# A change to a kernel

A Trainium2 kernel in raw Bass. Each change is traced through the code before it is run; then its result is given, and at the end why.

## The inputs

From the reference program:

~~~python
D_MODEL = 1024
BATCH = 1
SEQ = 512
DEPTH = 2
N_META = 16
CHUNK = 64
EPS = 1e-6
HG_HEADS = 4
HG_DIM = 128
HG_WIDTH = HG_HEADS * HG_DIM
RET_HEADS = 4
RET_DK = 32
RET_DV = 64
RET_QK_WIDTH = RET_HEADS * RET_DK
RET_V_WIDTH = RET_HEADS * RET_DV
ROPE_BASE = 10000.0
LRU_WIDTH = 256
LRU_BLOCKS = 4
LRU_BLOCK = LRU_WIDTH // LRU_BLOCKS
LRU_CONV = 4
LRU_C = 8.0
D_MIX = HG_WIDTH + RET_V_WIDTH + LRU_WIDTH
IN_SIZES = (HG_WIDTH, HG_WIDTH, HG_WIDTH, HG_WIDTH,
            RET_QK_WIDTH, RET_QK_WIDTH, RET_V_WIDTH, RET_V_WIDTH,
            LRU_WIDTH, LRU_WIDTH)
IN_COLS = sum(IN_SIZES)
IN_SPLITS = tuple(int(s) for s in np.cumsum(IN_SIZES)[:-1])
D_FF = 2816
FFN_CONV = 3
N_MIXERS = 2
N_ATTN_LAYERS = (DEPTH + 1) // 2
N_GMLP_LAYERS = DEPTH // 2
DIFF_HEADS = 8
DIFF_HEAD_DIM = D_MODEL // DIFF_HEADS // 2
DIFF_V_DIM = 2 * DIFF_HEAD_DIM
DIFF_QK_WIDTH = DIFF_HEADS * 2 * DIFF_HEAD_DIM
DIFF_V_WIDTH = DIFF_HEADS * DIFF_V_DIM
Q_BLOCK = 128
GMLP_GROUPS = 8
def setup_inputs(seed=0):
    out = dict(first_inputs(seed))
    for name, value in second_inputs(seed + 1).items():
        if name != "x":
            out[name + "_2"] = value
    return out
def setup_inputs(seed=0):
    import zlib
    import numpy as np
    out = dict(_drawn_inputs(seed))
    spreads = {}
    factors = {'lru_gate_a_b': 6.231, 'lru_gate_i_b': 4.59}
    for name, (base, spread) in spreads.items():
        noise = np.random.default_rng([zlib.crc32(name.encode()), seed]).standard_normal(out[name].shape)
        drawn = base * np.exp(spread * noise) if base else spread * noise
        out[name] = __import__('jax').numpy.asarray(drawn.astype(out[name].dtype))
    for name, factor in factors.items():
        out[name] = (out[name] * factor).astype(out[name].dtype)
    return out
~~~

## The kernel

This version passes the check below. Parts that the changes do not touch are left out, as marked.

~~~python
from contextlib import ExitStack
import numpy as np
import concourse.bass as bass
from concourse import mybir
F32 = mybir.dt.float32
F32R = mybir.dt.float32r
ALU = mybir.AluOpType
ACT = mybir.ActivationFunctionType
AX = mybir.AxisListType
ds = bass.ds
P = 128
D = 1024
KD = D // P
META, SEQ = 16, 512
T1 = META + SEQ
T2 = SEQ
# ... lines 17 to 19 left out
EPS, LN_EPS = 1e-6, 1e-5
TINY = 1e-30
ROOT_STEPS = 8
# ... lines 23 to 25 left out
HH, RH, RDK, RDV = 4, 4, 32, 64
AH, AD = 8, 64
# ... lines 28 to 31 left out
MIX_TILES = 26
CHUNKS = [(0, META)] + [(META + P * j, P) for j in range(SEQ // P)]
# ... lines 34 to 37 left out
TAPS = 4
def param_rows():
    rows = []
# ... lines 41 to 56 left out
ROWS = param_rows()
# ... lines 58 to 81 left out
    for (_, n), levels in zip((CHUNKS[0], CHUNKS[1]), (LEVELS[0], LEVELS[1][1:])):
        parts = [np.eye(P)[:, :n]]
# ... lines 84 to 93 left out
    for sign, scale in ((1, 1.0), (-1, RDK ** -0.5)):
# ... lines 95 to 102 left out
MIX_ORDER = [("prep", 0), ("slab", 12), ("slab", 13), ("heads", 0),
             ("prep", 1), ("slab", 14), ("slab", 15), ("slab", 16), ("heads", 1),
# ... lines 105 to 110 stand in the diff
        self.name, self.slabs, self.kc, self.source, self.base = name, slabs, kc, source, base
class Signal:
    def __init__(self, sem, events):
        self.sem = sem
        self.place = {e: n + 1 for n, e in enumerate(events)}
    def at(self, *event):
        return self.place[event]
def repeat(eng, start, stop, body):
    if stop - start == 1:
        body(start)
    elif stop > start:
        with eng.Fori(start, stop) as i:
            body(i)
def build(nc, a, out, upto=99):
    ctx = ExitStack()
    with ctx:
        def sb(name, cols, dt=F32):
            return ctx.enter_context(nc.sbuf_tensor(name, [P, cols], dt))
        def sem(name):
            return ctx.enter_context(nc.semaphore(name))
# ... lines 131 to 133 left out
        KC = HF
# ... lines 135 to 137 left out
        fresh = sb("fresh", 2 * T1)
        sqr = sb("sqr", 2 * T1)
        acc = sb("acc", T1)
# ... lines 141 to 146 stand in the diff
        sb("arena", left)
# ... lines 148 to 153 stand in the diff
            def sb(self, name, cols, dt=F32):
                t = nc.alloc_sbuf_tensor_at(f"{self.tag}_{name}", [P, cols], dt, offset=a0 + self.at)
                self.at += -(-cols * 4 // 32) * 32
                assert self.at <= left * 4, (self.tag, name, self.at, left * 4)
                return t
# ... lines 159 to 162 left out
        gatew = rt.sb("gatew", 8 * P)
        rg = Region("load")
# ... lines 165 to 167 left out
        rg = Region("mix")
        hg_gate = rg.sb("hg_gate", HH * T1)
        q = rg.sb("q", HH * T1)
        v = rg.sb("v", HH * T1)
        ret_gate = rg.sb("ret_gate", 2 * T1)
        lru_gate = rg.sb("lru_gate", 2 * T1)
        rq = rg.sb("rq", T1)
        rk = rg.sb("rk", T1)
        rv = rg.sb("rv", 2 * T1)
        XP = T1 + TAPS - 1
        lx = rg.sb("lx", 2 * XP)
        shared = rg.at
        logf = rg.sb("logf", HH * T1)
        kk = rg.sb("kk", HH * T1)
# ... lines 182 to 190 left out
# ... lines 191 to 202 stand in the diff
        lh = rg.sb("lh", 2 * T1)
        assert rg.at <= tables_at
        rg = Region("ffn")
# ... lines 206 to 212 left out
        rg = Region("att")
# ... lines 214 to 216 left out
        at = rg.sb("at", 2 * T2)
        avt = rg.sb("avt", 2 * T2)
        oa = rg.sb("oa", 2 * T2)
        stat = rg.sb("stat", 16)
        rg = Region("gm")
# ... lines 222 to 229 left out
        rg = Region("store")
        otok = rg.sb("otok", 4 * D)
        big = ctx.enter_context(nc.psum_tensor("big", [P, 2048], F32))
        misc = ctx.enter_context(nc.psum_tensor("misc", [P, 2048], F32))
        BANK = 512
# ... lines 235 to 285 left out
        norm_of, tile_of, fill_of = {}, {}, {}
# ... lines 287 to 312 left out
        par_in, tab_in, gatew_in, lam_in, ws_in = [sem(n) for n in ("par_in", "tab_in", "gatew_in", "lam_in", "ws_in")]
# ... lines 314 to 321 left out
        slab_done = sem("slab_done")
# ... lines 323 to 328 stand in the diff
        conv_step, silu_ready = sem("conv_step"), sem("silu_ready")
        prod_ready, hidh_ready, hid_ready = sem("prod_ready"), sem("hidh_ready"), sem("hid_ready")
        store_turned, store_copied, stored = sem("store_turned"), sem("store_copied"), sem("stored")
        L2 = range(2)
# ... lines 333 to 344 left out
        headout = Signal(sem("headout"), [(l, c, i) for l in L2 for c in CH for i in range(HH)])
        scored64 = Signal(sem("scored64"), [(l, c) for l in L2 for c in CH if c])
        p64_ready = Signal(sem("p64_ready"), [(l, c) for l in L2 for c in CH if c])
        upd_done = Signal(sem("upd_done"), [(l, c) for l in L2 for c in CH[:-1]])
        state_ready = Signal(sem("state_ready"), [(l, c) for l in L2 for c in CH[:-1]])
# ... lines 350 to 357 stand in the diff
        rvturned = Signal(sem("rvturned"), [(l,) for l in L2])
        rvtok_ready = Signal(sem("rvtok_ready"), [(l,) for l in L2])
        units = [(l, i, c) for l in L2 for i in range(RH) for c in CH]
        rscored = Signal(sem("rscored"), units)
        rdiag = Signal(sem("rdiag"), units)
        rrest = Signal(sem("rrest"), [u for u in units if u[2] < len(CHUNKS) - 1])
        rapplied = Signal(sem("rapplied"), units)
        pairs = [(l, p) for l in L2 for p in range(2)]
        ro_ready = Signal(sem("ro_ready"), pairs)
# ... lines 367 to 387 stand in the diff
        g_turned, g_tok, g_mixed, g_step = sem("g_turned"), sem("g_tok"), sem("g_mixed"), sem("g_step")
        def hc(k, T=T1):
            return h[:, ds(k * T1 + (T1 - T), T)]
        def c1(t, k, n=T1, off=0):
            return t[:, ds(k * T1 + off, n)]
        def c2(t, k, n=T2, off=0):
            return t[:, ds(k * T2 + off, n)]
        def pcol(name, l, k=0):
            c = COL[(name, l, k)]
            return par[:, c:c + 1]
        def pdyn(name, l, k):
            return par[:, ds(COL[(name, l, 0)] + k, 1)]
        def wide(ps, slot, T):
            at0 = slot * 1024 + (BANK - T1 // 2 if T == T1 else 0)
            return ps[:, at0:at0 + T]
        def parts(T):
            return [(0, T // 2), (T // 2, T // 2)] if T == T1 else [(0, T)]
        S_LB, S_OML, S_OMLS, S_SP, S_NSP, S_GQ, S_SUB, S_NLAM, S_TMP = 0, 8, 16, 24, 28, 32, 33, 34, 36
        def sm(c, n=1):
            return small[:, c:c + n]
# ... lines 408 to 480 left out
        def _(eng):
# ... lines 482 to 579 left out
            def mix(n, ph):
# ... lines 581 to 660 left out
                for what, x in MIX_ORDER:
                    if what == "slab":
                        tile(x)
                    elif what == "prep":
# ... lines 665 to 686 stand in the diff
                        eng.copy(rp[0:w, sl * T1 + w:sl * T1 + T1 - tk],
                                 misc[0:w, sl * 1024 + 496 + tk + w:sl * 1024 + 1024]).then_inc(rrest.sem, 1)
                for p in range(2):
                    eng.wait_ge(rapplied.sem, rapplied.at(l, 2 * p + 1, len(CHUNKS) - 1))
                    eng.copy(c1(ro, p), big[:, p * 1024 + 496:(p + 1) * 1024]).then_inc(ro_ready.sem, 1)
# ... lines 692 to 712 stand in the diff
            def attn(n, ph):
                win, wout = ph[2], ph[3]
                s0, t0, q0 = win.base, tile_of[n], fill_of[n]
# ... lines 716 to 732 left out
                def exps(u):
                    L = (u % 4 + 1) * P
# ... lines 735 to 768 left out
                for u in range(32):
# ... lines 770 to 772 left out
# ... lines 773 to 779 stand in the diff
                out_head(7)
                split_fresh(q0 + KD + 7, c1(xhigh, 7, T2))
                residual_squares(wout, n, t0 + 24, T2)
            def gmlp(n, ph):
                sv, su, so = ph[2:]
                t0, q0 = tile_of[n], fill_of[n]
# ... lines 786 to 794 left out
                def square(m):
                    eng.wait_ge(g_centred, m + 1)
                    if m >= 2:
                        eng.wait_ge(g_sum, 1 + NG + 1 + m - 1)
                    eng.activation(c1(sqr, m % 2, T2), c2(vv, m), ACT.Square).then_inc(g_sq, 1)
# ... lines 800 to 849 left out
        def _(eng):
# ... lines 851 to 909 left out
            link(eng.tensor_tensor(sm(S_NLAM), sm(S_TMP + 13), sm(S_TMP + 12), ALU.subtract))
            link(eng.tensor_scalar(sm(S_NLAM), sm(S_NLAM), LAM_INIT, None, ALU.subtract))
# ... lines 912 to 925 stand in the diff
                    ins.then_inc(root_step, 1)
                    eng.wait_ge(root_step, at + m + 1)
                step(0, eng.tensor_scalar(dst, src, eps, None, ALU.add))
                step(1, eng.tensor_scalar(bits, bits, -0.5, float(ROOT_BITS), ALU.mult, ALU.add))
                step(2, eng.scalar_tensor_tensor(out=t, in0=src, scalar=eps, in1=dst, op0=ALU.add, op1=ALU.mult))
                step(3, eng.tensor_tensor(t, t, dst, ALU.mult))
                step(4, eng.scalar_tensor_tensor(out=t, in0=t, scalar=ROOT_P, in1=t, op0=ALU.add, op1=ALU.mult))
                step(5, eng.scalar_tensor_tensor(out=dst, in0=t, scalar=ROOT_Q, in1=dst, op0=ALU.add, op1=ALU.mult))
                step(6, eng.scalar_tensor_tensor(out=t, in0=src, scalar=eps, in1=dst, op0=ALU.add, op1=ALU.mult))
                step(7, eng.scalar_tensor_tensor(out=t, in0=t, scalar=-0.5, in1=dst, op0=ALU.mult, op1=ALU.mult))
                eng.scalar_tensor_tensor(out=dst, in0=t, scalar=1.5, in1=dst, op0=ALU.add, op1=ALU.mult
                                         ).then_inc(done, 1)
                if ahead is None:
                    roots[0] += 1
            def give(q, write):
                if q >= 2:
                    eng.wait_ge(x_ready, q - 1)
                write(q % 2).then_inc(fresh_ready, 1)
            def split_low(q, high, low):
                eng.wait_ge(xhigh_ready, q + 1)
                n = high.shape[-1]
# ... lines 947 to 954 stand in the diff
# ... lines 955 to 1031 left out
            def mix(n, ph):
# ... lines 1033 to 1098 left out
                def heads(c):
# ... lines 1100 to 1109 left out
                    if c < len(CHUNKS) - 1:
# ... lines 1111 to 1113 left out
                        else:
# ... lines 1115 to 1120 left out
                            ins.then_inc(state_ready.sem, 1)
                eng.wait_ge(logf_ready.sem, logf_ready.at(l))
                for what, x in MIX_ORDER:
                    if what == "prep":
# ... lines 1125 to 1142 stand in the diff
                        split_low(qq + i - 1, c1(xhigh, i - 1), c1(xlow, i - 1))
                for x, (t, name) in enumerate(((rq, "q"), (rk, "k"))):
                    cos, sin = (rotary[:, (2 * x + y) * T1:(2 * x + y + 1) * T1] for y in range(2))
                    eng.wait_ge(rotated.sem, rotated.at(l, name))
                    if x:
                        eng.wait_ge(rope_step.sem, rope_step.at(l, "q", 2))
                    eng.tensor_tensor(rtmp[:, :], wide(misc, x, T1), sin, ALU.mult).then_inc(rope_step.sem, 1)
# ... lines 1150 to 1159 stand in the diff
                        eng.tensor_tensor(rp[0:w, sl * T1:sl * T1 + w],
                                          misc[0:w, sl * 1024 + 496 + tk:sl * 1024 + 496 + tk + w],
                                          square("causal", w, w), ALU.mult).then_inc(rdiag.sem, 1)
                for p in range(2):
# ... lines 1164 to 1206 stand in the diff
                residual(wout, n, t0 + MIX_TILES, T1)
            def attn(n, ph):
                win, wout = ph[2], ph[3]
                s0, t0, q0 = win.base, tile_of[n], fill_of[n]
                for x, gain in enumerate((sm(S_GQ), pcol("attn_k_norm_2", 0))):
                    def body(i):
                        for s in range(2):
                            k = 8 * x + 2 * i + s
# ... lines 1215 to 1221 stand in the diff
                    body(0)
                    repeat(eng, 1, 4, body)
                roots[0] += 16
                def maxima(u):
                    b = u % 4
                    L = (b + 1) * P
# ... lines 1228 to 1238 left out
                def combine(u):
                    L = (u % 4 + 1) * P
# ... lines 1241 to 1250 left out
                    A = c2(aa, sl, L)
                    eng.tensor_scalar(A, ex[:, sl * 1024 + 512:sl * 1024 + 512 + L], rec[:, 1:2], None, ALU.mult
                                      ).then_inc(astep, 1)
# ... lines 1254 to 1267 stand in the diff
                maxima(0)
                for u in range(32):
                    m, b = u // 4, u % 4
                    if u + 1 < 32:
# ... lines 1272 to 1280 stand in the diff
            def gmlp(n, ph):
                sv, su, so = ph[2:]
                t0, q0 = tile_of[n], fill_of[n]
# ... lines 1284 to 1362 left out
        def _(eng):
# ... lines 1364 to 1381 left out
            def plain_pair(st, tile0, i, T, xh=None, xl=None, before=None, width=T1):
                for s in range(2):
                    slab_ready(st.base + 2 * i + s)
                    slot_free(s, tile0 // 2 + i)
                    slab(s, st.kc, xh or xhigh, xl or xlow, T, s, width=width,
# ... lines 1387 to 1399 stand in the diff
                return mm
            eng.wait_ge(tab_in, 48)
            eng.wait_ge(par_in, 16 * len(par_loads))
            for n in range(NROW_TILES):
                rows = min(P, len(ROWS) - n * P)
# ... lines 1405 to 1430 left out
            def mix(n, ph):
# ... lines 1432 to 1514 left out
                for what, x in MIX_ORDER:
                    if what == "slab":
                        tile(x)
                    elif what == "heads":
# ... lines 1519 to 1532 stand in the diff
                        src = rv[:, p * T1 + tk:p * T1 + tk + w]
                        mm = eng.transpose(dst, src, ident) if w == P else eng.matmul(
                            dst, src, ident, start=True, stop=True)
                mm.then_inc(rvturned.sem, 1)
# ... lines 1537 to 1575 left out
                for p in range(2):
                    eng.wait_ge(ro_ready.sem, ro_ready.at(l, p))
# ... lines 1578 to 1594 stand in the diff
                win, wout = ph[2], ph[3]
                s0, t0, q0 = win.base, tile_of[n], fill_of[n]
                def ms(pair, s):
                    k = 2 * pair + s
                    eng.wait_ge(tile_out[s], t0 // 2 + pair + 1)
# ... lines 1600 to 1620 left out
                def score(u):
                    m, b = u // 4, u % 4
                    L = (b + 1) * P
# ... lines 1624 to 1632 left out
                def turn(k):
# ... lines 1634 to 1638 left out
                    for j in range(b or 4):
# ... lines 1640 to 1650 stand in the diff
                                        start=j == 0, stop=j == b)
                    mm.then_inc(aapplied, 1)
# ... lines 1653 to 1658 left out
                for u in range(32):
# ... lines 1660 to 1662 left out
                        score(u + 2)
# ... lines 1664 to 1677 stand in the diff
                sv, su, so = ph[2:]
# ... lines 1679 to 1685 stand in the diff
                    eng.transpose(misc[:, (g % 2) * 1024:(g % 2) * 1024 + P], wraw[:, g * P:(g + 1) * P], ident
# ... lines 1687 to 1738 left out
            for tb in range(4):
                for half in range(2):
# ... lines 1741 to 1743 left out
                    for j in range(4):
                        mm = eng.transpose(misc[:, (k % 4) * 512 + j * P:(k % 4) * 512 + (j + 1) * P],
                                           h[:, (4 * half + j) * T1 + META + tb * P:(4 * half + j) * T1 + META + (tb + 1) * P],
                                           ident)
                    mm.then_inc(store_turned, 1)
def kernel(upto=99, **inputs):
    import concourse.bacc as bacc
    from concourse.bass_utils import run_bass_kernel_spmd
    nc = bacc.Bacc("TRN2", target_bir_lowering=False, num_devices=1)
    arrays, args = {}, {}
    for name, value in {**{k: np.ascontiguousarray(v) for k, v in inputs.items()}, **constants()}.items():
        arrays[f"in_{name}"] = value
        args[name] = nc.dram_tensor(f"in_{name}", value.shape, F32, kind="ExternalInput").ap()
    result = nc.dram_tensor("result", (SEQ, D), F32, kind="ExternalOutput").ap()
    build(nc, args, result, upto)
    r = run_bass_kernel_spmd(nc, [arrays], core_ids=[0])
    return r.results[0]["result"].reshape(1, SEQ, D)
~~~

## The check

Each version is built for the chip and then run in the instruction-level simulator with its race detector on. The run must end, and the outputs must be finite and agree with the reference within bounds. A version can fail by a data race, a semaphore race, a deadlock, NaN or inf, wrong values, a read of memory that it has not written, or a refusal by the build. The simulator fills memory that was never written with NaN and refuses most reads of bytes that still belong to an earlier tile.

## Change 1, to the kernel above

~~~diff
--- before.py
+++ after.py
@@ -105,6 +105,7 @@
              ("prep", 2), ("slab", 17), ("slab", 18), ("slab", 19), ("heads", 2),
              ("prep", 3), ("slab", 20), ("slab", 21), ("slab", 22), ("heads", 3),
              ("prep", 4), ("slab", 23), ("slab", 24), ("slab", 25), ("heads", 4)]
+LRU_AT = {(0, 3): (0, 0), (1, 1): (1, 0), (1, 3): (0, 1), (2, 2): (1, 1)}
 SMALL_AT = (3, 16, 38)
 class Stage:
     def __init__(self, name, slabs, kc, source, base):
@@ -141,6 +142,8 @@
         rstd = sb("rstd", T1)
         par = sb("par", NROW_TILES * P)
         small = sb("small", 64)
+        rcol = sb("rcol", 24)
+        rcol2 = sb("rcol2", 24)
         squares = sb("squares_sb", len(SQUARES) * P)
         left = (nc.sbuf_bytes_remaining // 4) // 64 * 64 - 64
         a0 = -(-nc.sbuf_base // 64) * 64
@@ -148,6 +151,13 @@
         def square(name, rows=P, cols=P):
             k = SQUARES.index(name) * P
             return squares[0:rows, k:k + cols]
+        def blocks(T):
+            if T == T1:
+                return [(0, 0, META)] + [(t, t, P) for t, _ in CHUNKS[1:]]
+            return [(t, t, P) for t in range(0, T, P)]
+        def by_block(bank, slot, T):
+            at0 = slot * 1024 + (496 if T == T1 else 0)
+            return bank[:, at0:at0 + T]
         class Region:
             def __init__(self, tag, start=0):
                 self.tag, self.at = tag, start
@@ -191,12 +201,12 @@
         assert rg.at <= tables_at
         xlev, elev, psc = fresh, sqr, (acc, rstd)
         rg = Region("mix2", shared)
-        rp = rg.sb("rp", 2 * T1)
-        rvtok = rg.sb("rvtok", 5 * 256)
-        ro = rg.sb("ro", 2 * T1)
-        rtmp = rg.sb("rtmp", T1)
         cv = rg.sb("cv", 2 * T1)
         lr = rg.sb("lr", 2 * T1)
+        rp = rg.sb("rp", 2 * T1)
+        ro = rg.sb("ro", 2 * T1)
+        rvtok = rg.sb("rvtok", 5 * 256)
+        rtmp = rg.sb("rtmp", T1)
         li = rg.sb("li", 2 * T1)
         la = rg.sb("la", 2 * T1)
         lt = rg.sb("lt", 2 * T1)
@@ -323,6 +333,7 @@
         tile_out = [sem(f"tile_out{n}") for n in range(2)]
         squared, summed = sem("squared"), sem("summed")
         ms_done, rstd_ready = sem("ms_done"), sem("rstd_ready")
+        rstd_spread, rstd_wide = sem("rstd_spread"), sem("rstd_wide")
         fresh_ready, xhigh_ready, x_ready = sem("fresh_ready"), sem("xhigh_ready"), sem("x_ready")
         final_done = sem("final_done")
         z_ready = sem("z_ready")
@@ -350,8 +361,9 @@
         o_ready = Signal(sem("o_ready"), [(l, c) for l in L2 for c in CH])
         gates_ready = Signal(sem("gates_ready"), [(l, x) for l in L2 for x in ("hg", "ret", "lru")])
         osq_ready = Signal(sem("osq_ready"), [(l,) for l in L2])
-        oms_done = Signal(sem("oms_done"), [(l, i) for l in L2 for i in range(HH)])
-        orstd = Signal(sem("orstd"), [(l, i) for l in L2 for i in range(HH)])
+        oms_done = Signal(sem("oms_done"), [(l,) for l in L2])
+        orstd = Signal(sem("orstd"), [(l,) for l in L2])
+        ospread = Signal(sem("ospread"), [(l, i) for l in L2 for i in range(HH)])
         oscaled = Signal(sem("oscaled"), [(l, i) for l in L2 for i in range(HH)])
         rotated = Signal(sem("rotated"), [(l, x) for l in L2 for x in "qk"])
         rope_step = Signal(sem("rope_step"), [(l, x, n) for l in L2 for x in "qk" for n in range(3)])
@@ -367,21 +379,26 @@
         rmean = Signal(sem("rmean"), pairs)
         rcentred = Signal(sem("rcentred"), pairs)
         rsq = Signal(sem("rsq"), pairs)
-        rvar = Signal(sem("rvar"), pairs)
-        rnorm_step = Signal(sem("rnorm_step"), [(l, p, n) for l, p in pairs for n in range(2)])
+        rvar = Signal(sem("rvar"), [(l,) for l in L2])
+        rrstd = Signal(sem("rrstd"), [(l,) for l in L2])
+        rspread = Signal(sem("rspread"), pairs)
+        rnormed = Signal(sem("rnormed"), pairs)
         pad_zero = Signal(sem("pad_zero"), [(l,) for l in L2])
         cv_start = Signal(sem("cv_start"), pairs)
         cv_step = Signal(sem("cv_step"), [(l, p, n) for l, p in pairs for n in range(3)])
         gated = Signal(sem("gated"), [(l, p, x) for l, p in pairs for x in "ai"])
         gsig = Signal(sem("gsig"), [(l, p, x) for l, p in pairs for x in "ai"])
         lru_exp = Signal(sem("lru_exp"), pairs)
-        lru_step = Signal(sem("lru_step"), [(l, p, n) for l, p in pairs for n in range(7)])
-        lru_root, root_step = sem("lru_root"), sem("root_step")
+        lru_step = Signal(sem("lru_step"), [(l, p, n) for l, part in ((l, part) for l in L2 for part in ((0, 0), (1, 0), (0, 1), (1, 1)))
+                                           for p in part[:1] for n in (range(4) if part[1] == 0 else range(4, 6))])
+        lru_root = Signal(sem("lru_root"), pairs)
+        root_step = sem("root_step")
         qms_done, qrstd, qn_ready = sem("qms_done"), sem("qrstd"), sem("qn_ready")
         ascored, amasked, amax_ready = sem("ascored"), sem("amasked"), sem("amax_ready")
         aexp_ready, astep, a_ready = sem("aexp_ready"), sem("astep"), sem("a_ready")
         aturned, atok_ready, aapplied = sem("aturned"), sem("atok_ready"), sem("aapplied")
         ao_ready, aosq, aoms, aorstd = sem("ao_ready"), sem("aosq"), sem("aoms"), sem("aorstd")
+        aospread = sem("aospread")
         ws_turned, ws_ready = sem("ws_turned"), sem("ws_ready")
         g_sum, g_stat, g_statv = sem("g_sum"), sem("g_stat"), sem("g_statv")
         g_centred, g_sq, g_scaled, g_affine = sem("g_centred"), sem("g_sq"), sem("g_scaled"), sem("g_affine")
@@ -665,22 +682,36 @@
                         prep(x)
                     else:
                         heads(x)
-                eng.wait_ge(tile_out[1], (t0 + MIX_TILES) // 2)
-                eng.activation(hg_gate[:, :], hg_gate[:, :], ACT.Silu).then_inc(gates_ready.sem, 1)
-                eng.activation(ret_gate[:, :], ret_gate[:, :], ACT.Silu).then_inc(gates_ready.sem, 1)
-                eng.activation(lru_gate[:, :], lru_gate[:, :], ACT.Gelu_apprx_tanh).then_inc(gates_ready.sem, 1)
                 eng.wait_ge(o_ready.sem, o_ready.at(l, len(CHUNKS) - 1))
                 eng.activation(kk[:, :], q[:, :], ACT.Square).then_inc(osq_ready.sem, 1)
+                eng.wait_ge(tile_out[1], (t0 + MIX_TILES) // 2)
+                for p in range(2):
+                    eng.activation(c1(cv, p), lx[:, p * XP + TAPS - 1:(p + 1) * XP], ACT.Identity,
+                                   bias=pcol("lru_conv_b", l, p), scale=pcol("lru_conv_w", l, 2 * (TAPS - 1) + p)
+                                   ).then_inc(cv_start.sem, 1)
+                eng.activation(hg_gate[:, :], hg_gate[:, :], ACT.Silu).then_inc(gates_ready.sem, 1)
+                for p in range(2):
+                    for x, (name, dst) in enumerate((("lru_gate_a_b", lr), ("lru_gate_i_b", li))):
+                        eng.wait_ge(gated.sem, gated.at(l, p, "ai"[x]))
+                        eng.activation(c1(dst, p), wide(big, x, T1), ACT.Sigmoid, bias=pcol(name, l, p)
+                                       ).then_inc(gsig.sem, 1)
                 for k in range(HH):
                     split_fresh(q0 + KD + k, c1(xhigh, k))
-                eng.wait_ge(oms_done.sem, oms_done.at(l, HH - 1))
                 eng.wait_ge(rvturned.sem, rvturned.at(l))
                 eng.copy(rvtok[0:META, 0:256], big[0:META, 0:256])
                 eng.copy(rvtok[:, 256:1280], big[:, 256:1280]).then_inc(rvtok_ready.sem, 1)
+                for p in range(2):
+                    eng.wait_ge(gsig.sem, gsig.at(l, 1, "i"))
+                    eng.activation(c1(la, p), c1(lr, p), ACT.Exp, scale=sm(S_NSP + 2 * l + p))
+                    eng.activation(c1(lt, p), c1(lr, p), ACT.Tanh, scale=sm(S_SP + 2 * l + p)).then_inc(lru_exp.sem, 1)
                 for i in range(RH):
                     for c, (tk, w) in enumerate(CHUNKS[:-1]):
                         u = units.index((l, i, c))
                         sl = u % 2
+                        if (i, c) == (1, 2):
+                            for p in range(2):
+                                eng.wait_ge(lru_step.sem, lru_step.at(l, p, 3))
+                                eng.activation(c1(lt, p), c1(lt, p), ACT.Sqrt).then_inc(lru_root.sem, 1)
                         eng.wait_ge(rdiag.sem, u + 1)
                         if u >= 2:
                             eng.wait_ge(rapplied.sem, u - 1)
@@ -692,21 +723,10 @@
                 for p in range(2):
                     eng.wait_ge(rcentred.sem, rcentred.at(l, p))
                     eng.activation(c1(rp, p), c1(ro, p), ACT.Square).then_inc(rsq.sem, 1)
+                eng.activation(ret_gate[:, :], ret_gate[:, :], ACT.Silu).then_inc(gates_ready.sem, 1)
+                eng.activation(lru_gate[:, :], lru_gate[:, :], ACT.Gelu_apprx_tanh).then_inc(gates_ready.sem, 1)
                 for p in range(2):
                     split_fresh(q0 + KD + 4 + p, c1(xhigh, 4 + p))
-                for p in range(2):
-                    eng.activation(c1(cv, p), lx[:, p * XP + TAPS - 1:(p + 1) * XP], ACT.Identity,
-                                   bias=pcol("lru_conv_b", l, p), scale=pcol("lru_conv_w", l, 2 * (TAPS - 1) + p)
-                                   ).then_inc(cv_start.sem, 1)
-                for p in range(2):
-                    for x, (name, dst) in enumerate((("lru_gate_a_b", lr), ("lru_gate_i_b", li))):
-                        eng.wait_ge(gated.sem, gated.at(l, p, "ai"[x]))
-                        eng.activation(c1(dst, p), wide(misc, x, T1), ACT.Sigmoid, bias=pcol(name, l, p)
-                                       ).then_inc(gsig.sem, 1)
-                eng.wait_ge(gsig.sem, gsig.at(l, 1, "i"))
-                for p in range(2):
-                    eng.activation(c1(la, p), c1(lr, p), ACT.Exp, scale=sm(S_NSP + 2 * l + p))
-                    eng.activation(c1(lt, p), c1(lr, p), ACT.Tanh, scale=sm(S_SP + 2 * l + p)).then_inc(lru_exp.sem, 1)
                 for p in range(2):
                     split_fresh(q0 + KD + 6 + p, c1(xhigh, 6 + p))
                 residual_squares(wout, n, t0 + MIX_TILES, T1)
@@ -773,7 +793,7 @@
                     copy_turned(5 * m + b + 1)
                     if b == 0 and m:
                         out_head(m - 1)
-                    if b == 2 and m:
+                    if b == 3 and m:
                         split_fresh(q0 + KD + m - 1, c1(xhigh, m - 1, T2))
                     if b == 3 and m < 7:
                         copy_turned(5 * (m + 1))
@@ -912,14 +932,15 @@
             def clear_sum(j, T):
                 if j:
                     eng.wait_ge(ms_done, j)
+                    eng.wait_ge(root_step, roots[0] * ROOT_STEPS)
                 eng.memset(acc[:, 0:T], 0.0).then_inc(summed, 1)
             def add_squares(j, k, s, T):
                 eng.wait_ge(squared, 8 * j + k + 1)
                 eng.wait_ge(summed, 9 * j + 1 + k)
                 eng.tensor_tensor(acc[:, 0:T], acc[:, 0:T], c1(sqr, s, T), ALU.add).then_inc(summed, 1)
             roots = [0]
-            def root(dst, src, eps, done, ahead=None):
-                t = acc[:, 0:dst.shape[-1]]
+            def root(dst, src, eps, done, tmp=acc, ahead=None):
+                t = tmp[:, 0:dst.shape[-1]]
                 at = ((0 if ahead is None else ahead) + roots[0]) * ROOT_STEPS
                 bits = dst.bitcast(mybir.dt.int32)
                 def step(m, ins):
@@ -947,8 +968,10 @@
                 eng.tensor_tensor(low, c1(fresh, q % 2, n), high.bitcast(F32), ALU.subtract).then_inc(x_ready, 1)
             def norm_root(j, T):
                 eng.wait_ge(ms_done, j + 1)
-                root(rstd[:, 0:T], wide(misc, 0, T), EPS, rstd_ready)
-                eng.wait_ge(rstd_ready, j + 1)
+                root(rcol[:, 0:len(blocks(T))], misc[:, 0:len(blocks(T))], EPS, rstd_ready, rcol2)
+                eng.wait_ge(rstd_spread, j + 1)
+                eng.tensor_copy(rstd[:, 0:T], by_block(misc, 0, T)).then_inc(rstd_wide, 1)
+                eng.wait_ge(rstd_wide, j + 1)
             def norm(n, name, l):
                 j, q0 = norm_of[n], fill_of[n]
                 T = norm_T[j]
@@ -1125,18 +1148,24 @@
                         prep(x)
                     elif what == "heads":
                         heads(x)
+                for p in range(2):
+                    eng.wait_ge(cv_start.sem, cv_start.at(l, p))
+                    for m in range(TAPS - 1):
+                        if m:
+                            eng.wait_ge(cv_step.sem, cv_step.at(l, p, m - 1))
+                        eng.scalar_tensor_tensor(out=c1(cv, p), in0=lx[:, p * XP + m:p * XP + m + T1],
+                                                 scalar=pcol("lru_conv_w", l, 2 * m + p), in1=c1(cv, p),
+                                                 op0=ALU.mult, op1=ALU.add).then_inc(cv_step.sem, 1)
+                qq = q0 + KD
+                eng.wait_ge(oms_done.sem, oms_done.at(l))
+                root(rcol[:, 0:20], misc[:, 0:20], EPS, orstd.sem, rcol2)
                 eng.wait_ge(gates_ready.sem, gates_ready.at(l, "hg"))
                 eng.wait_ge(slab_done, s0 + MIX_TILES)
-                qq = q0 + KD
                 for i in range(HH + 1):
                     if i < HH:
-                        eng.wait_ge(oms_done.sem, oms_done.at(l, i))
-                        if i:
-                            eng.wait_ge(oscaled.sem, oscaled.at(l, i - 1))
-                        root(rstd[:, :], wide(misc, i % 2, T1), EPS, orstd.sem)
-                        eng.wait_ge(orstd.sem, orstd.at(l, i))
+                        eng.wait_ge(ospread.sem, ospread.at(l, i))
                         eng.scalar_tensor_tensor(out=c1(q, i), in0=c1(q, i), scalar=pcol("hg_norm_g", l),
-                                                 in1=rstd[:, :], op0=ALU.mult, op1=ALU.mult).then_inc(oscaled.sem, 1)
+                                                 in1=by_block(misc, i % 2, T1), op0=ALU.mult, op1=ALU.mult).then_inc(oscaled.sem, 1)
                         eng.wait_ge(oscaled.sem, oscaled.at(l, i))
                         give(qq + i, lambda s: eng.tensor_tensor(c1(fresh, s), c1(q, i), c1(hg_gate, i), ALU.mult))
                     if i:
@@ -1150,10 +1179,28 @@
                     eng.tensor_tensor(t[:, :], t[:, :], cos, ALU.mult).then_inc(rope_step.sem, 1)
                     eng.wait_ge(rope_step.sem, rope_step.at(l, name, 1))
                     eng.tensor_tensor(t[:, :], t[:, :], rtmp[:, :], ALU.add).then_inc(rope_step.sem, 1)
+                def recurrence(p, part):
+                    A, TH, I = c1(la, p), c1(lt, p), c1(li, p)
+                    def chain(m, ins):
+                        ins.then_inc(lru_step.sem, 1)
+                        eng.wait_ge(lru_step.sem, lru_step.at(l, p, m))
+                    if part == 0:
+                        eng.wait_ge(lru_exp.sem, lru_exp.at(l, p))
+                        chain(0, eng.tensor_tensor(c1(lh, p), A, A, ALU.mult))
+                        chain(1, eng.scalar_tensor_tensor(out=TH, in0=c1(lh, p), scalar=1.0, in1=TH,
+                                                          op0=ALU.add, op1=ALU.mult))
+                        chain(2, eng.tensor_scalar(TH, TH, 0.0, None, ALU.max))
+                        chain(3, eng.tensor_tensor(I, I, c1(cv, p), ALU.mult))
+                    else:
+                        eng.wait_ge(lru_root.sem, lru_root.at(l, p))
+                        chain(4, eng.tensor_tensor(I, I, TH, ALU.mult))
+                        chain(5, eng.tensor_tensor_scan(c1(lh, p), A, I, 0.0, ALU.mult, ALU.add))
                 for i in range(RH):
                     for c, (tk, w) in enumerate(CHUNKS):
                         u = units.index((l, i, c))
                         sl = u % 2
+                        if (i, c) in LRU_AT:
+                            recurrence(*LRU_AT[i, c])
                         eng.wait_ge(rscored.sem, u + 1)
                         if u >= 2:
                             eng.wait_ge(rapplied.sem, u - 1)
@@ -1164,43 +1211,21 @@
                     eng.wait_ge(rmean.sem, rmean.at(l, p))
                     eng.tensor_tensor(c1(ro, p), c1(ro, p), wide(misc, p, T1), ALU.subtract).then_inc(rcentred.sem, 1)
                 eng.wait_ge(gates_ready.sem, gates_ready.at(l, "ret"))
+                eng.wait_ge(rvar.sem, rvar.at(l))
+                root(rcol[:, 0:20], misc[:, 0:20], EPS, rrstd.sem, rcol2)
                 for p in range(3):
                     if p < 2:
-                        eng.wait_ge(rvar.sem, rvar.at(l, p))
-                        root(rtmp[:, :], wide(misc, p, T1), EPS, rnorm_step.sem)
-                        eng.wait_ge(rnorm_step.sem, rnorm_step.at(l, p, 0))
+                        eng.wait_ge(rspread.sem, rspread.at(l, p))
                         eng.scalar_tensor_tensor(out=c1(ro, p), in0=c1(ro, p), scalar=pcol("ret_norm_g", l),
-                                                 in1=rtmp[:, :], op0=ALU.mult, op1=ALU.mult).then_inc(rnorm_step.sem, 1)
-                        eng.wait_ge(rnorm_step.sem, rnorm_step.at(l, p, 1))
+                                                 in1=by_block(misc, p, T1), op0=ALU.mult, op1=ALU.mult
+                                                 ).then_inc(rnormed.sem, 1)
+                        eng.wait_ge(rnormed.sem, rnormed.at(l, p))
                         give(qq + 4 + p, lambda s: eng.tensor_tensor(c1(fresh, s), c1(ro, p), c1(ret_gate, p), ALU.mult))
                     if p:
                         split_low(qq + 3 + p, c1(xhigh, 3 + p), c1(xlow, 3 + p))
-                for p in range(2):
-                    eng.wait_ge(cv_start.sem, cv_start.at(l, p))
-                    for m in range(TAPS - 1):
-                        if m:
-                            eng.wait_ge(cv_step.sem, cv_step.at(l, p, m - 1))
-                        eng.scalar_tensor_tensor(out=c1(cv, p), in0=lx[:, p * XP + m:p * XP + m + T1],
-                                                 scalar=pcol("lru_conv_w", l, 2 * m + p), in1=c1(cv, p),
-                                                 op0=ALU.mult, op1=ALU.add).then_inc(cv_step.sem, 1)
                 eng.wait_ge(gates_ready.sem, gates_ready.at(l, "lru"))
                 for p in range(3):
                     if p < 2:
-                        A, TH, I = c1(la, p), c1(lt, p), c1(li, p)
-                        def chain(m, ins, p=p):
-                            ins.then_inc(lru_step.sem, 1)
-                            eng.wait_ge(lru_step.sem, lru_step.at(l, p, m))
-                        eng.wait_ge(lru_exp.sem, lru_exp.at(l, p))
-                        chain(0, eng.tensor_tensor(c1(lh, p), A, A, ALU.mult))
-                        chain(1, eng.scalar_tensor_tensor(out=TH, in0=c1(lh, p), scalar=1.0, in1=TH,
-                                                          op0=ALU.add, op1=ALU.mult))
-                        chain(2, eng.tensor_scalar(TH, TH, 0.0, None, ALU.max))
-                        root(rtmp[:, :], TH, TINY, lru_root)
-                        eng.wait_ge(lru_root, 2 * l + p + 1)
-                        chain(3, eng.tensor_tensor(TH, TH, rtmp[:, :], ALU.mult))
-                        chain(4, eng.tensor_tensor(I, I, c1(cv, p), ALU.mult))
-                        chain(5, eng.tensor_tensor(I, I, TH, ALU.mult))
-                        chain(6, eng.tensor_tensor_scan(c1(lh, p), A, I, 0.0, ALU.mult, ALU.add))
                         give(qq + 6 + p, lambda s: eng.tensor_tensor(c1(fresh, s), c1(lh, p), c1(lru_gate, p), ALU.mult))
                     if p:
                         split_low(qq + 5 + p, c1(xhigh, 5 + p), c1(xlow, 5 + p))
@@ -1215,7 +1240,7 @@
                             eng.wait_ge(qms_done, k + 1)
                             if not isinstance(k, int) or k:
                                 eng.wait_ge(qn_ready, k)
-                            root(rstd[:, 0:T2], misc[:, s * 1024:s * 1024 + T2], EPS, qrstd, k)
+                            root(rstd[:, 0:T2], misc[:, s * 1024:s * 1024 + T2], EPS, qrstd, ahead=k)
                             eng.wait_ge(qrstd, k + 1)
                             eng.scalar_tensor_tensor(out=c2(qkv, k), in0=c2(qkv, k), scalar=gain, in1=rstd[:, 0:T2],
                                                      op0=ALU.mult, op1=ALU.mult).then_inc(qn_ready, 1)
@@ -1254,14 +1279,17 @@
                     eng.wait_ge(astep, 3 * u + 3)
                     eng.scalar_tensor_tensor(out=A, in0=ex[:, sl * 1024:sl * 1024 + L], scalar=rec[:, 0:1], in1=A,
                                              op0=ALU.mult, op1=ALU.add).then_inc(a_ready, 1)
-                def out_norm(m):
+                def out_root(m):
+                    at0 = 1024 + (m % 2) * 512
                     eng.wait_ge(aoms, m + 1)
                     if m:
-                        eng.wait_ge(fresh_ready, q0 + KD + m)
-                    root(rstd[:, 0:T2], big[:, 1024 + (m % 2) * 512:1536 + (m % 2) * 512], EPS, aorstd)
-                    eng.wait_ge(aorstd, m + 1)
+                        eng.wait_ge(aospread, m)
+                    root(rcol[:, 0:4], big[:, at0:at0 + 4], EPS, aorstd, rcol2)
+                def out_norm(m):
+                    eng.wait_ge(aospread, m + 1)
                     give(q0 + KD + m, lambda s: eng.scalar_tensor_tensor(
-                        out=c1(fresh, s, T2), in0=c2(oa, m % 2), scalar=sm(S_SUB), in1=rstd[:, 0:T2],
+                        out=c1(fresh, s, T2), in0=c2(oa, m % 2), scalar=sm(S_SUB),
+                        in1=big[:, 1024 + (m % 2) * 512:1536 + (m % 2) * 512],
                         op0=ALU.mult, op1=ALU.mult))
                 eng.wait_ge(slab_done, s0 + 24)
                 eng.wait_ge(qn_ready, 16)
@@ -1272,9 +1300,12 @@
                         maxima(u + 1)
                     combine(u)
                     if b == 1 and m:
+                        out_root(m - 1)
+                    if b == 2 and m:
                         out_norm(m - 1)
-                    if b == 2 and m:
+                    if b == 3 and m:
                         split_low(q0 + KD + m - 1, c1(xhigh, m - 1, T2), c1(xlow, m - 1, T2))
+                out_root(7)
                 out_norm(7)
                 split_low(q0 + KD + 7, c1(xhigh, 7, T2), c1(xlow, 7, T2))
                 residual(wout, n, t0 + 24, T2)
@@ -1387,13 +1418,27 @@
                          before=before if s == 0 else None)
             def operand(q0):
                 return lambda k: eng.wait_ge(x_ready, q0 + k + 1)
+            def column_means(dst, col, mat, src, T, heads=1):
+                for j, (x0, _, _) in enumerate(blocks(T)):
+                    mm = eng.matmul(dst[:, col + j * heads:col + (j + 1) * heads], src[:, x0:x0 + P],
+                                    square(mat)[:, 0:P:P // heads], start=True, stop=True)
+                return mm
+            def row_spread(dst, slot, col, T, heads=1):
+                for j, (_, lo, w) in enumerate(blocks(T)):
+                    at0 = slot * 1024 + (496 if T == T1 else 0)
+                    for i in range(heads):
+                        r = P // heads
+                        c = col + j * heads + i
+                        mm = eng.matmul(dst[i * r:(i + 1) * r, at0 + lo:at0 + lo + w],
+                                        rcol[:, c:c + 1].to_broadcast([P, r]), square("identity", P, w),
+                                        start=True, stop=True)
+                return mm
             def norm_sum(j):
                 T = norm_T[j]
                 eng.wait_ge(summed, 9 * (j + 1))
-                for c, n in parts(T):
-                    mm = eng.matmul(wide(misc, 0, T)[:, c:c + n], square("mean1024"), acc[:, c:c + n],
-                                    start=True, stop=True)
-                mm.then_inc(ms_done, 1)
+                column_means(misc, 0, "mean1024", acc, T).then_inc(ms_done, 1)
+                eng.wait_ge(rstd_ready, j + 1)
+                row_spread(misc, 0, 0, T).then_inc(rstd_spread, 1)
             def spread(dst, mat, src, T):
                 for c, n in parts(T):
                     mm = eng.matmul(dst[:, c:c + n], mat, src[:, c:c + n], start=True, stop=True)
@@ -1519,14 +1564,27 @@
                         heads(x)
                 eng.wait_ge(osq_ready.sem, osq_ready.at(l))
                 for i in range(HH):
-                    if i >= 2:
-                        eng.wait_ge(orstd.sem, orstd.at(l, i - 2))
-                    spread(wide(misc, i % 2, T1), square("mean128"), c1(kk, i), T1).then_inc(oms_done.sem, 1)
-                for x, t in enumerate((rq, rk)):
-                    eng.wait_ge(orstd.sem, orstd.at(l, 2 + x))
-                    spread(wide(misc, x, T1), square("rotate"), t, T1).then_inc(rotated.sem, 1)
+                    mm = column_means(misc, 5 * i, "mean128", c1(kk, i), T1)
+                mm.then_inc(oms_done.sem, 1)
+                eng.wait_ge(gatew_in, 16 * 8)
                 for s in range(2):
                     tile_wait(MIX_TILES - 2 + s)
+                for p in range(2):
+                    eng.wait_ge(cv_step.sem, cv_step.at(l, p, TAPS - 2))
+                    for x in range(2):
+                        if p:
+                            eng.wait_ge(gsig.sem, gsig.at(l, p - 1, "ai"[x]))
+                        w0 = ((l * 2 + x) * 2 + p) * P
+                        spread(wide(big, x, T1), gatew[:, w0:w0 + P], c1(cv, p), T1).then_inc(gated.sem, 1)
+                eng.wait_ge(orstd.sem, orstd.at(l))
+                for i in range(HH):
+                    if i >= 2:
+                        eng.wait_ge(oscaled.sem, oscaled.at(l, i - 2))
+                    row_spread(misc, i % 2, 5 * i, T1).then_inc(ospread.sem, 1)
+                for x, t in enumerate((rq, rk)):
+                    eng.wait_ge(oscaled.sem, oscaled.at(l, 2 + x))
+                    spread(wide(misc, x, T1), square("rotate"), t, T1).then_inc(rotated.sem, 1)
+                eng.wait_ge(gsig.sem, gsig.at(l, 1, "i"))
                 for c, (tk, w) in enumerate(CHUNKS):
                     for p in range(2):
                         dst = big[0:w, c * 256 + p * P:c * 256 + (p + 1) * P]
@@ -1578,17 +1636,11 @@
                     spread(wide(misc, p, T1), square("mean64"), c1(ro, p), T1).then_inc(rmean.sem, 1)
                 for p in range(2):
                     eng.wait_ge(rsq.sem, rsq.at(l, p))
-                    spread(wide(misc, p, T1), square("mean64"), c1(rp, p), T1).then_inc(rvar.sem, 1)
-                eng.wait_ge(gatew_in, 16 * 8)
+                    mm = column_means(misc, 10 * p, "mean64", c1(rp, p), T1, heads=2)
+                mm.then_inc(rvar.sem, 1)
+                eng.wait_ge(rrstd.sem, rrstd.at(l))
                 for p in range(2):
-                    eng.wait_ge(cv_step.sem, cv_step.at(l, p, TAPS - 2))
-                    for x in range(2):
-                        if p:
-                            eng.wait_ge(gsig.sem, gsig.at(l, p - 1, "ai"[x]))
-                        else:
-                            eng.wait_ge(rnorm_step.sem, rnorm_step.at(l, x, 0))
-                        w0 = ((l * 2 + x) * 2 + p) * P
-                        spread(wide(misc, x, T1), gatew[:, w0:w0 + P], c1(cv, p), T1).then_inc(gated.sem, 1)
+                    row_spread(misc, p, 10 * p, T1, heads=2).then_inc(rspread.sem, 1)
                 plain_pair(wout, t0 + MIX_TILES, 0, T1, before=operand(q0 + KD))
                 repeat(eng, 1, KD // 2, lambda i: plain_pair(wout, t0 + MIX_TILES, i, T1))
             def attn(n, ph):
@@ -1640,11 +1692,17 @@
                         src = c2(qkv, 16 + m, P, j * P) if b == 0 else c2(aa, (4 * m + b - 1) % 2, P, j * P)
                         mm = eng.transpose(big[:, (k % 2) * 512 + j * P:(k % 2) * 512 + (j + 1) * P], src, ident)
                     mm.then_inc(aturned, 1)
+                def out_means(m):
+                    eng.wait_ge(aosq, m + 1)
+                    column_means(big, 1024 + (m % 2) * 512, "mean128", c1(sqr, m % 2, T2), T2).then_inc(aoms, 1)
+                def out_spread(m):
+                    eng.wait_ge(aorstd, m + 1)
+                    row_spread(big[:, 1024 + (m % 2) * 512:1536 + (m % 2) * 512], 0, 0, T2).then_inc(aospread, 1)
                 def apply(u):
                     m, b = u // 4, u % 4
                     eng.wait_ge(atok_ready, 5 * m + b + 2)
                     if b == 0 and m >= 2:
-                        eng.wait_ge(aorstd, m - 1)
+                        eng.wait_ge(fresh_ready, q0 + KD + m - 1)
                     o = big[:, 1024 + (m % 2) * 512 + b * P:1024 + (m % 2) * 512 + (b + 1) * P]
                     for j in range(b + 1):
                         mm = eng.matmul(o, c2(avt, m % 2, P, j * P), c2(at, u % 2, P, j * P),
@@ -1664,14 +1722,13 @@
                     if b == 3 and m < 7:
                         turn(5 * (m + 1))
                     apply(u)
-                    if (b == 1 and m) :
-                        eng.wait_ge(aosq, m)
-                        k = (m - 1) % 2
-                        spread(big[:, 1024 + k * 512:1536 + k * 512], square("mean128"), c1(sqr, k, T2), T2
-                               ).then_inc(aoms, 1)
-                eng.wait_ge(aosq, 8)
-                spread(big[:, 1536:2048], square("mean128"), c1(sqr, 1, T2), T2).then_inc(aoms, 1)
-                eng.wait_ge(aorstd, 8)
+                    if b == 1 and m:
+                        out_means(m - 1)
+                    if b == 2 and m:
+                        out_spread(m - 1)
+                out_means(7)
+                out_spread(7)
+                eng.wait_ge(fresh_ready, q0 + KD + 8)
                 plain_pair(wout, t0 + 24, 0, T2, before=operand(q0 + KD))
                 repeat(eng, 1, KD // 2, lambda i: plain_pair(wout, t0 + 24, i, T2))
             def gmlp(n, ph):
@@ -1679,7 +1736,7 @@
                 t0, q0 = tile_of[n], fill_of[n]
                 plain_pair(sv, t0, 0, T2, before=operand(q0))
                 eng.wait_ge(ws_in, 32)
-                eng.wait_ge(rstd_ready, norm_of[n] + 1)
+                eng.wait_ge(rstd_wide, norm_of[n] + 1)
                 for g in range(8):
                     if g >= 2:
                         eng.wait_ge(ws_ready, g - 1)
~~~

### Trace

1. Hunks in order.
- `LRU_AT` places four recurrence parts at units of the retention loop.
- `rcol`, `rcol2` (24 columns each); helpers `blocks` and `by_block` (window 496..1024 of a slot).
- mix2 order becomes cv, lr, rp, ro, rvtok, rtmp, li and so on.
- Semaphores: `rstd_spread`, `rstd_wide`, `ospread`, `rrstd`, `rspread`, `rnormed`, `aospread`; `lru_step` reordered, `lru_root` now a Signal.
- ScalarE mix: conv start, sigmoids, exp/tanh moved early; Sqrt added; ret and lru gates moved late.
- ScalarE attn: `split_fresh` moved to b == 3.
- VectorE: `root` takes `tmp`; `clear_sum` gains a wait; norm, head norms, retention norm and `out_norm` use column roots.
- TensorE: `column_means`, `row_spread`; gate matmuls move to `big`; attn gets `out_means`/`out_spread`; gmlp waits `rstd_wide`.

2. Is the column arithmetic right? `column_means` uses `src[:, x0:x0+P]` as stationary, so output partitions are tokens, and one matrix column as moving. For T1 the blocks start at 0, 16, 144, 272, 400; the last ends at 528, inside the source. Block 0 computes 128 tokens and uses 16. `row_spread` puts `rcol[:, c:c+1]` broadcast to r columns against `square("identity", P, w)`, giving rcol[token] on every row. Each matmul has start and stop, so cleared has_written bits lose no data. With heads=2 the moving columns are 0 and 64, and outputs go to partitions 0:64 and 64:128 with columns 10p+2j+i, maximum 19. Hg columns are 5i+j, maximum 19. All of `misc[:, 0:20]` is written before the root reads it.

3. Does an output cross a bank? For T1 the pieces are 496..512, then 512..640 up to 896..1024. Slot 1 is the same plus 1024. T2 starts at 0. None crosses.

4. Can means and spreads collide? Bank 0 of misc holds columns 0:20 and 496:512. The root's last source read is step 6, waited before the final instruction that increments `orstd`, and TensorE waits on that. Same for `rstd_ready`, `rrstd`, `aorstd`. Slot 0 is rewritten for i=2 after `oscaled.at(l, 0)`; rotation waits `oscaled` 2 and 3, the last readers of slots 0 and 1. For `rvar`, p=0 writes bank 0 after rsq 0, hence after rcentred 0; VectorE may then be reading `wide(misc, 1, T1)`, columns 1272..1800, banks 2 and 3. Disjoint. Closed.

5. rcol and rcol2 reuse: the hg root follows a norm whose `rstd_spread` wait was met. The retention root follows `ospread` for i=3. `out_root(m)` waits `aospread, m`; m=0 follows the attn norm. Each PE signal also follows the root's final write. Closed.

6. Does the new region order expose kk or logf? A T1 pair is 2*528*4 = 4224 bytes, a multiple of 32. logf is 8448 bytes, so cv and lr cover it exactly and rp and ro cover kk exactly. ScalarE writes cv after `o_ready` for the last chunk; the heads' use of logf feeds that output. It writes lr and li after `gated`, behind the osq wait on TensorE. kk is read by `column_means`; VectorE waits `oms_done` before rp. The scalar wait on `oms_done` is gone, but it writes rvtok only after `rvturned`, later in TensorE order, and ro later still. Closed for the printed accesses; lines 182 to 190 are left out, and what they alias is not shown.

7. Gates in `big`: `wide(big, x, T1)` is 248..776 and 1272..1800. TensorE first runs `tile_wait` on both last tiles. For p=1 each x waits `gsig` of p=0 for the same window. The rv transposes wait `gsig.at(l, 1, "i")`. The two x windows have no common bank. Closed.

8. Deadlock before the retention loop? ScalarE gives cv_start, VectorE does six conv steps before waiting for `oms_done`, TensorE does means, then gates, then waits `orstd`. ScalarE's sigmoids need only the gates. VectorE then needs the hg gate, raised before the sigmoids, and `ospread`. No cycle. Conv now precedes the `slab_done` wait, but it reads lx through `cv_start`, after `tile_out[1]`, and ScalarE runs `tile(x)` itself in order. The pad columns' writer is in left-out lines.

9. lru_step counts for l=0: p0 steps 0..3 are 1..4, p1 steps 0..3 are 5..8, p0 steps 4,5 are 9,10, p1 are 11,12. VectorE runs (0,0) at unit (0,3), (1,0) at (1,1), (0,1) at (1,3), (1,1) at (2,2): same order. ScalarE at (1,2) waits 4 and 8, reached at VectorE's (1,1) before that unit's own waits; its earlier units need only ScalarE copies up to (1,1), already issued. VectorE at (1,3) then waits `lru_root` 1. For l=1 everything shifts by 12. `lru_exp` precedes the ScalarE loop, so unit (0,3) is satisfied.

10. Values: TH = (1+A²)·tanh, clamped at 0, and Sqrt replaces TH times its reciprocal root. Zero gives zero, no NaN. The Trainium skill gives sqrt a loose generation budget, but 58 ULP measured; small against a numeric bound.

11. Gate order: hg, then ret after both rsq, then lru, matching the event order. VectorE waits ret only after both rcentred. No cycle. `gates_ready` lru precedes the split for heads 4 and 5, so the last gives are fed.

12. norm: TensorE now blocks on `rstd_ready` within `norm_sum`. VectorE's `norm_root` waits `ms_done`, roots, then waits `rstd_spread`, copies misc to rstd and waits `rstd_wide`. gmlp's misc transposes wait `rstd_wide`, the new last reader. Other phases, save the final norm, start with operands from `x_ready`, which follows the copy. `clear_sum` waits for root steps already waited inside `root`, so it cannot block; the qk call passes `ahead=k` by name.

13. attn, middle trip m=3. Unit (3,1): TensorE runs `out_means(2)` in bank 2 of big, VectorE `out_root(2)`. Unit (3,2): `out_spread(2)` after apply, VectorE `out_norm(2)` after combine of that same unit, so apply is not starved. ScalarE splits at (3,3), VectorE `split_low` at (3,3). Unit (4,0): apply waits `fresh_ready` q0+KD+3, exactly `out_norm(2)`. oa[0] is overwritten by out_head(4), after apply of head 4, behind that wait. First trip m=0 has no norm. Last: means 7, root 7, spread 7, norm 7, then `fresh_ready` q0+KD+8 before plain_pair reuses big. Closed.

14. Operands: each new VectorE instruction has one PSUM input; outputs are SBUF. Matmul inputs are SBUF, and M of 64 starts at partition 0 or 64. SBUF growth is 192 bytes a partition; the total cannot be formed.

15. No fault follows from the printed lines. The riskiest access is ScalarE's early write of cv and lr over logf; `eng.wait_ge(o_ready.sem, o_ready.at(l, len(CHUNKS) - 1))` closes it. Residual risk sits in left-out aliases and in the space assertions. The forecast is a pass.

Verdict before the run: it passes the check (chance of passing: 80 in 100).

### Result

The version passed the check.

## Why change 1 passed

A near version was refused by the build:

~~~text
AssertionError: matmul: the stationary operand (lhsT) lowers to [[24, 128], [1, 1], [0, 128]], which must be a [K, M] pattern with exactly one free dimension (got 3 dims including the partition dim); slice or rearrange lhsT so its free dims merge (the compiler back end: "RHS AP can only have one free dimension")
  line 1393, in build: @block.tensor
  line 1785, in _: norm_sum(norm_of[n])
  line 1438, in norm_sum: row_spread(misc, 0, 0, T).then_inc(rstd_spread, 1)
  line 1430, in row_spread: mm = eng.matmul(dst[:, at0 + lo:at0 + lo + w], rows, square("identity", P, w),
~~~

From that version to this one:

~~~diff
--- before.py
+++ after.py
@@ -123,5 +123,5 @@
         with eng.Fori(start, stop) as i:
             body(i)
-def build(nc, a, out, upto=1):
+def build(nc, a, out, upto=99):
     ctx = ExitStack()
     with ctx:
@@ -202,10 +202,10 @@
         xlev, elev, psc = fresh, sqr, (acc, rstd)
         rg = Region("mix2", shared)
-        rp = rg.sb("rp", 2 * T1)
-        rvtok = rg.sb("rvtok", 5 * 256)
-        ro = rg.sb("ro", 2 * T1)
-        rtmp = rg.sb("rtmp", T1)
         cv = rg.sb("cv", 2 * T1)
         lr = rg.sb("lr", 2 * T1)
+        rp = rg.sb("rp", 2 * T1)
+        ro = rg.sb("ro", 2 * T1)
+        rvtok = rg.sb("rvtok", 5 * 256)
+        rtmp = rg.sb("rtmp", T1)
         li = rg.sb("li", 2 * T1)
         la = rg.sb("la", 2 * T1)
@@ -1427,7 +1427,10 @@
                 for j, (_, lo, w) in enumerate(blocks(T)):
                     at0 = slot * 1024 + (496 if T == T1 else 0)
-                    rows = rcol[:, col + j * heads:col + (j + 1) * heads].unsqueeze(2).to_broadcast([P, heads, P // heads])
-                    mm = eng.matmul(dst[:, at0 + lo:at0 + lo + w], rows, square("identity", P, w),
-                                    start=True, stop=True)
+                    for i in range(heads):
+                        r = P // heads
+                        c = col + j * heads + i
+                        mm = eng.matmul(dst[i * r:(i + 1) * r, at0 + lo:at0 + lo + w],
+                                        rcol[:, c:c + 1].to_broadcast([P, r]), square("identity", P, w),
+                                        start=True, stop=True)
                 return mm
             def norm_sum(j):
@@ -1801,5 +1804,5 @@
                                            ident)
                     mm.then_inc(store_turned, 1)
-def kernel(upto=1, **inputs):
+def kernel(upto=99, **inputs):
     import concourse.bacc as bacc
     from concourse.bass_utils import run_bass_kernel_spmd
~~~

The nearest risk is the new stationary operand of `row_spread`. The near version built it as `rcol[:, col + j * heads:col + (j + 1) * heads].unsqueeze(2).to_broadcast([P, heads, P // heads])`. With `heads` 1 the message shows it lowering to `[[24, 128], [1, 1], [0, 128]]`, two free dimensions, and states the deciding rule: `lhsT` must be a [K, M] pattern with exactly one free dimension. The call blamed is `row_spread(misc, 0, 0, T)`, so the size-1 dimension alone was enough for the refusal.

This version loops over `i` and passes `rcol[:, c:c + 1].to_broadcast([P, r])`, whose only free dimension is the zero-step one. With two heads, each matmul writes its own `dst[i * r:(i + 1) * r, ...]`, starting at partition 0 or 64.

The other fragile place is the early `cv` write. In the near order rp, rvtok, ro and rtmp put `cv` at byte 15680 of the shared area. `kk` ends at 16896, so 1216 bytes, 304 columns of its last head, overlap. ScalarE writes `cv` with no wait on `oms_done`, while TensorE may still read `c1(kk, 3)`. The new order puts cv and lr exactly over `logf`, 8448 bytes. That race in the near order is not run.

On a chip. No chip run of this version is shown, and a pass in the simulator leaves that open.

The trace in hindsight. The forecast was right. Step 6 decided the memory question, with correct sums: 4224 bytes a pair, 8448 for `logf`. Step 9's `lru_step` counts also recount correctly, but its "everything shifts by 12" holds for `lru_step` alone: `lru_root` has two events a layer and shifts by 2. Step 14 is false in "each new VectorE instruction has one PSUM input": inside `root`, `step(3, eng.tensor_tensor(t, t, dst, ALU.mult))` now works on `rcol2` and `rcol` and has none. The limit is at most one, and no printed new instruction exceeds it. Step 14 also checked memory and start partition of the matmul operands, but never counted the free dimensions of `lhsT`, the rule on which the near version failed. Steps 6 and 8 leaned on left-out lines, for aliases past `kk` and the pad columns; step 14 left the space total unformed. The pass settles these for the simulator and the build only.

To carry over. When a matmul's stationary operand becomes a broadcast view, write out its lowered pattern and count the free dimensions, a size-1 one included. When writes are moved earlier into a reused region, recompute the byte overlap with whatever is still being read.
